# A change to a kernel

A Trainium2 kernel in raw Bass. Each change is traced through the code before it is run; then its result is given, and at the end why.

## The inputs

From the reference program:

~~~python
D_MODEL = 1024
BATCH = 1
SEQ = 1024
DEPTH = 2
DEC_BATCH = 8
DEC_SEQ = 8
PAST_LEN = 1024
PAGE_SIZE = 128
N_A = (DEPTH + 1) // 2
N_C = DEPTH // 2
HD = 64
H_A = (D_MODEL // 2) // HD
KVH = 2
HPG = H_A // KVH
L_CMP = 32
L_SEL = 64
N_SEL = 8
WINDOW = 512
ROPE_THETA = 10000.0
Q_BLOCK = 128
FORCE_BONUS = 1.0e4
NEG_INF = -1.0e30
TINY = 1.0e-30
C_B = D_MODEL // 2
CONV_W = 31
D_C = D_MODEL
POOL_WINDOWS = (2, 4, 8, 16)
N_POOL_GROUPS = 4
G_C = D_C // N_POOL_GROUPS
POOL_HIST = max(POOL_WINDOWS) - 1
D_FF = int(math.ceil(8 * D_MODEL / 3 / 256)) * 256
ALPHA = (2 * DEPTH) ** 0.25
BETA = (8 * DEPTH) ** -0.25
Q_COLS = H_A * HD
KV_COLS = KVH * HD
GATE_COLS = 3 * H_A
IN_A = Q_COLS + 6 * KV_COLS + GATE_COLS + 2 * C_B
OUT_A = Q_COLS + C_B
kernel_name = 'nsa_conformer_pool_deepnorm_step'
~~~

The reference program's inputs, by name, type and shape:

~~~text
x_prompt: float32 [1, 1024, 1024]
x_sample: float32 [8, 8, 1024]
cache_kv: float32 [1, 80, 128, 4, 2, 64]
state_win: float32 [1, 8, 512, 2, 2, 64]
state_conv: float32 [1, 8, 30, 512]
state_pool: float32 [1, 8, 15, 1024]
page_table: int32 [8, 8]
w_in_a: float32 [1, 1024, 2328]
w_cmp_k: float32 [1, 32, 64, 64]
pe_cmp_k: float32 [1, 32, 64]
w_cmp_v: float32 [1, 32, 64, 64]
pe_cmp_v: float32 [1, 32, 64]
conv_w: float32 [1, 31, 512]
conv_b: float32 [1, 512]
conv_ln_g: float32 [1, 512]
conv_ln_b: float32 [1, 512]
w_out_a: float32 [1, 1024, 1024]
w_in_c: float32 [1, 1024, 1024]
w_grp_c: float32 [1, 4, 256, 256]
scale_c: float32 [1, 1024]
w_out_c: float32 [1, 1024, 1024]
ln1_g: float32 [2, 1024]
ln1_b: float32 [2, 1024]
ln2_g: float32 [2, 1024]
ln2_b: float32 [2, 1024]
w1: float32 [2, 1024, 2816]
w3: float32 [2, 1024, 2816]
w2: float32 [2, 2816, 1024]
~~~

## The kernel

This version passes the check below. Parts that the changes do not touch are left out, as marked.

~~~python
from contextlib import ExitStack
import concourse.bass as bass
from concourse import mybir
F32 = mybir.dt.float32
F32R = mybir.dt.float32r
I32 = mybir.dt.int32
ACT = mybir.ActivationFunctionType
ALU = mybir.AluOpType
AX = mybir.AxisListType
P = 128
D = 1024
KT = D // P
NP_TOK = 1024
SB, SS = 8, 8
T = NP_TOK + SB * SS
CH = 364
NCH = 3
TP = CH * NCH
LAST = NP_TOK - 2 * CH
HD, G, R = 64, 2, 4
QT_N = NP_TOK // P
CW = 31
CT = 4
UEP = CW - 1 + NP_TOK
UES = CW - 1 + SS
UEW = UEP + SB * UES
FT = 22
# ... lines 28 to 33 stand in the diff
EPS = 1e-5
SCALE = HD ** -0.5
ALPHA = 4 ** 0.25
# ... lines 37 to 42 left out
IN_ORDER = ["ks", "kw", "gb0", "ga0", "kc", "vc", "vs", "gb1", "ga1", "vw", "gb2", "ga2",
            "q0", "q1", "gb3", "ga3", "q2", "q3", "gl"]
KV_AT = {"kc": 0, "vc": 1, "ks": 2, "vs": 3, "kw": 4, "vw": 5}
N_IN = len(IN_ORDER)
N_FFN = 3 * FT
AT_IN, AT_OUT = 0, N_IN
AT_F0 = AT_OUT + KT
AT_INC = AT_F0 + N_FFN
# ... lines 51 to 54 left out
RING = 3
EARLY = 24
assert N_W % RING == 0 and EARLY % RING == 0
PR_CW, PR_CB, PR_CG, PR_CN = 0, CT * CW, CT * CW + 4, CT * CW + 8
PR_SC = PR_CN + 4
PR_LN = PR_SC + 8
PR_N = PR_LN + 64
# ... lines 62 to 71 left out
SC_N = SC_SIN + NB * (1 + SB) + 3
def build(nc, xT, wst, params, consts, att_c, smp_c, cosT, sinT, pe_t, cw_k, cw_v, hist_c, hist_p, invc,
# ... lines 74 to 76 left out
    def place(name, shape, dt, at):
        return nc.alloc_sbuf_tensor_at(name, shape, dt, offset=at)
    def size(*dims):
        n = 4
        for d in dims:
            n *= d
        return -(-n // 32) * 32
    def region(n):
        at = base[0]
        base[0] += n
        return at
    r_x = region(2 * size(KT, TP))
# ... lines 89 to 93 left out
    XH = place("XH", [P, KT, TP], F32R, r_x)
    XL = place("XL", [P, KT, TP], F32R, r_x + size(KT, TP))
    XHf, XLf = XH[:, :, :].bitcast(F32), XL[:, :, :].bitcast(F32)
    Y = place("Y", [P, KT, TP], F32, r_y)
# ... lines 98 to 101 left out
    CST = place("CST", [P, 3, P], F32, r_c)
    PR = place("PR", [P, PR_N], F32, r_c + size(3 * P))
    ident, ones_d, ones_c = CST[:, 0, :], CST[:, 1, :], CST[:, 2, :]
    QT = place("QT", [P, R, TP], F32, r_y)
    KV4 = place("KV4", [P, 4, TP], F32, r_y + size(R, TP))
    KV2 = place("KV2", [P, 2, TP], F32, r_f)
    CA = place("CA", [P, CT, TP], F32, r_f + size(2, TP))
    r_u = r_f + size(2, TP) + size(CT, TP)
    UE = place("UE", [P, CT, UEW], F32, r_u)
    r_t = r_u + size(CT, UEW)
    COS = place("COS", [P, TP], F32, r_t)
    SIN = place("SIN", [P, TP], F32, r_t + size(TP))
    ROT = place("ROT", [P, TP], F32, r_t + 2 * size(TP))
    SG = place("SG", [P, TP], F32, r_t + 3 * size(TP))
    GT = place("GT", [24, TP], F32, r_t + 3 * size(TP))
    PTAB = place("PTAB", [1, 64], I32, r_t + 4 * size(TP))
# ... lines 118 to 129 stand in the diff
    KVP = [place(f"KVP{i}", [P, 16, 2, P], F32, r_x + i * g_bytes) for i in range(2)]
    KWS = [place(f"KWS{i}", [P, 2, W_HIST], F32, r_x + i * g_bytes + size(16, 256)) for i in range(2)]
# ... lines 132 to 134 left out
    SMC = place("SMC", [P, SC_N], F32, r_x + 2 * g_bytes + size(24, P))
# ... lines 136 to 144 left out
    VBD = scratch("VBD", [P, G, R * HD])
# ... lines 146 to 152 left out
    ST = scratch("ST", [P, 288])
    assert a[0] <= r_t + 3 * size(TP), (a[0], r_t)
    KR = place("KR", [P, 2, NB * (1 + SB)], F32, a[0] - size(288) - size(256) - size(512) - size(1024))
    f = [r_f]
    def ffn_t(name, shape, dt=F32):
        t = place(name, shape, dt, f[0])
        f[0] += size(*shape[1:])
        return t
    HH = ffn_t("HH", [P, 2, TP], F32R)
    HL = ffn_t("HL", [P, 2, TP], F32R)
    HHf = HH[:, :, :].bitcast(F32)
# ... lines 164 to 170 stand in the diff
    SUM = place("SUM", [P, 2, PUW], F32, s_at)
    POUT = place("POUT", [P, KT, 9, PH], F32, s_at + size(2, PUW))
    INV = place("INV", [P, 4, 16], F32, s_at + size(2, PUW) + size(KT, 9, PH))
    assert s_at + size(2, PUW) + size(KT, 9, PH) + 256 <= end
    SQC = place("SQC", [P, CT, CH], F32, pb_at)
    RSC = place("RSC", [P, CH], F32, pb_at + size(CT, CH))
    gsc = nc.dram_tensor("gate_bounce", (SB * SS, 24), F32, kind="Internal").ap()
    with ctx:
        PS = ctx.enter_context(nc.psum_tensor("PS", [P, 8, 512], F32))
        def sem(name):
            return ctx.enter_context(nc.semaphore(name))
        raw_loaded = [sem(f"raw_loaded{i}") for i in range(RING)]
        hi_done, pool_turn = sem("hi_done"), sem("pool_turn")
        w_split = sem("w_split")
        w_free = sem("w_free")
        c_loaded = sem("c_loaded")
# ... lines 187 to 189 left out
        full = {s: sem(f"full_{s}") for s in ("in", "out", "f0", "inc", "grp", "outc", "f1")}
        free = {s: sem(f"free_{s}") for s in ("in", "out", "inc", "grp", "outc")}
        set_free = {s: [sem(f"set_free_{s}_{q}") for q in range(2)] for s in ("f0", "f1")}
# ... lines 193 to 197 left out
        roped = sem("roped")
        gated = sem("gated")
# ... lines 200 to 206 stand in the diff
        job_done = sem("job_done")
        cmp_acc = sem("cmp_acc")
        att_c_loaded = sem("att_c_loaded")
        smp_c_loaded = sem("smp_c_loaded")
# ... lines 211 to 214 left out
        g_out, g_in = sem("g_out"), sem("g_in")
# ... lines 216 to 222 left out
        ms_hi = sem("ms_hi")
        ln_in, ln_mean, ln_cent, ln_sq = sem("ln_in"), sem("ln_mean"), sem("ln_cent"), sem("ln_sq")
# ... lines 225 to 230 stand in the diff
        p_pv, p_mixed = sem("p_pv"), sem("p_mixed")
        p_ot, p_ohi, p_olo = sem("p_ot"), sem("p_ohi"), sem("p_olo")
# ... lines 233 to 237 left out
        y_free = [sem("y_free0"), sem("y_free1")]
# ... lines 239 to 264 left out
        def turns():
# ... lines 266 to 273 left out
            for h in range(2):
                yield [(KR[:, 1, NB * (1 + 4 * h + j):NB * (2 + 4 * h + j)], P, NB) for j in range(4)], \
                    VCS[:, 4 * h:4 * h + 4, :], NB
# ... lines 277 to 282 stand in the diff
            sp.dma_start(PR[:, :], params).then_inc(c_loaded, 16)
            for k in range(KT):
                sp.dma_start(XRAW[:, k, :], xT[k]).then_inc(x_loaded, 16)
            sp.dma_start(COS[:, :], cosT).then_inc(c_loaded, 16)
# ... lines 287 to 291 left out
            def weights(start, n):
                with sp.Fori(0, n // RING) as it:
                    for s in range(RING):
                        sp.wait_ge(w_split, it * RING + start + s + 1)
                        sp.dma_start(RAW[:, s, :], wst[bass.ds(it * RING + start + s, 1), :, :]
                                     .rearrange("a p n -> (a p) n")).then_inc(raw_loaded[s], 16)
            weights(0, EARLY)
# ... lines 299 to 354 stand in the diff
                sp.dma_start(Y[:, k, :], xT[k]).then_inc(x_again, 16)
# ... lines 356 to 369 left out
        def _(pe):
            pe.sem_inc(w_free, RING)
            used = [0]
            def passes(out, w, x, start, stop):
                mm = pe.matmul(out, w[0], x[0], start=start, stop=False)
                if used[0]:
                    mm.then_inc(w_free, used[0])
                    used[0] = 0
                pe.matmul(out, w[1], x[0], start=False, stop=False)
                return pe.matmul(out, w[0], x[1], start=False, stop=stop)
            def weight(s, col):
                return WH[:, s, col:col + P], WL[:, s, col:col + P]
            def tile(n, s, bank_set, st, col=0, ks=range(KT), release=True, chunk_wait=None):
                pe.wait_ge(w_split, n + (1 + RING))
                for c in range(NCH):
                    if chunk_wait:
                        chunk_wait(c)
                    for q, k in enumerate(ks):
                        mm = passes(PS[:, 3 * bank_set + c, 0:CH], weight(s, col + q * P),
                                    (XH[:, k, c * CH:(c + 1) * CH], XL[:, k, c * CH:(c + 1) * CH]),
                                    q == 0, q == len(ks) - 1)
# ... lines 391 to 424 stand in the diff
            def compress(out, w, src):
                for p in range(NB):
# ... lines 427 to 443 stand in the diff
            pe.wait_ge(roped, 6)
            for n, (srcs, _, rows) in enumerate(TURNS):
# ... lines 446 to 462 left out
            for gi in range(4):
# ... lines 464 to 519 left out
                for bb, g, rows, feat, q, at in pairs():
# ... lines 521 to 524 left out
                    mm = pe.matmul(PS[rows, 7, 2 * HD:3 * HD], PTB[0:SS, 0, 4 * P + j:4 * P + j + 32],
                                   VN[:, 0, 2 * gi + bb, feat], start=False, stop=True)
                mm.then_inc(s_pv, 1)
# ... lines 528 to 534 stand in the diff
                feat = slice(g * HD, g * HD + HD)
# ... lines 536 to 603 left out
            pe.wait_ge(p_olo, QT_N)
            pe.wait_ge(p_mixed, 2 * QT_N)
            project("out", AT_OUT, KT)
            def ffn(st, layer, n0):
# ... lines 608 to 620 stand in the diff
                                            (HH[:, q, c * CH:(c + 1) * CH], HL[:, q, c * CH:(c + 1) * CH]),
# ... lines 622 to 628 stand in the diff
                    for q in range(2):
                        hidden(at + (n0 + q), (n0 + 4 + q) % RING, q, it * 2)
# ... lines 631 to 643 stand in the diff
                for m in range(2):
                    pe.wait_ge(free["grp"], 2 * g + m + 1)
                    tile(n, n % RING, m, "grp", col=(g % 2) * 512 + m * 256, ks=range(2 * g, 2 * g + 2),
# ... lines 647 to 656 stand in the diff
                act.sem_inc(s, 2)
            for s in set_free.values():
                act.sem_inc(s[0], 1)
            def banks(s):
# ... lines 661 to 667 stand in the diff
            rots = sgs = 0
            act.wait_ge(hist_loaded, 16 * CT)
            for n, name in enumerate(IN_ORDER):
# ... lines 671 to 696 left out
                elif name == "gl":
                    act.wait_ge(sg_free, CT)
                    act.activation(chunks(GT[0:24, :]), src[0:24], ACT.Sigmoid).then_inc(gl_done, 1)
                    act.wait_ge(gl_done, 1)
                else:
# ... lines 702 to 711 stand in the diff
            act.activation(GN[:, :, :].rearrange("p i n -> p (i n)"), PS[:, 4 + T_GATE % 2, 0:QT_N * 24], ACT.Copy).then_inc(turned_out, 1)
            act.wait_ge(turned, T_VBD + 1)
            act.wait_ge(vbd_zero, 1)
            for g in range(G):
                for r in range(R):
                    ins = act.activation(VBD[32 * r:32 * r + 32, g, r * HD:(r + 1) * HD],
# ... lines 718 to 722 left out
            for gi in range(4):
# ... lines 724 to 732 left out
                for kind in range(2):
# ... lines 734 to 744 left out
                    else:
                        act.wait_ge(s_pv, 3 * gi + 2)
# ... lines 747 to 771 stand in the diff
                i, g, kind, r, k0, nk = units[n]
                if kind == "cmp":
                    act.wait_ge(p_cin, 2 * i + g + 1)
                    act.activation(ST[:, 0:P], ST[:, 0:P], ACT.Exp, scale=SCALE).then_inc(p_cexp, 1)
# ... lines 776 to 778 left out
                at = 208 + 4 * (kind == "sel") + r
# ... lines 780 to 796 left out
            def ffn(st):
                def pair(it, first_pair):
                    for q in range(2):
# ... lines 800 to 808 left out
                        act.activation(HH[:, q, :], HT[:, q, :], ACT.Copy).then_inc(hh_done[q], 1)
                pair(0, True)
                with act.Fori(1, FG) as it:
# ... lines 812 to 821 stand in the diff
            act.dma_start(INV[:, :, :], invc).then_inc(inv_loaded, 16)
# ... lines 823 to 831 left out
                act.sem_inc(free["inc"], 1)
# ... lines 833 to 836 left out
            for m in range(KT):
                act.wait_ge(d_done, 2 * (m + 1))
                act.wait_ge(full["inc"], KT)
                act.activation(XH[:, m, 0:NP_TOK], UP[:, m, PH:PUP], ACT.Copy).then_inc(dh_done, 1)
                act.activation(XH[:, m, NP_TOK:T].rearrange("p (b s) -> p b s", b=SB),
                               UP[:, m, PUP:].rearrange("p (b u) -> p b u", b=SB)[:, :, PH:], ACT.Copy).then_inc(dh_done, 1)
# ... lines 843 to 856 stand in the diff
            def link(ins):
                chain[0] += 1
                ins.then_inc(dv, 1)
                dve.wait_ge(dv, chain[0])
# ... lines 861 to 922 left out
            rope(QT[:, 3, :])
# ... lines 924 to 930 stand in the diff
            link(dve.tensor_copy(QS[:, :, :, :].rearrange("p b r s -> p r b s"),
# ... lines 932 to 940 stand in the diff
                o = q ^ 1
# ... lines 942 to 948 left out
            for gi in range(4):
# ... lines 950 to 992 left out
                for g in range(G):
                    for bb in range(2):
                        at = (2 * gi + bb) * SS
# ... lines 996 to 1029 stand in the diff
            link(dve.memset(XL[:, 0:4, T:TP].bitcast(F32), 0.0))
            def mask(n):
                i, g, kind, r, k0, nk = units[n]
# ... lines 1033 to 1124 left out
            pairs_done = [0]
            def ffn(st):
                def hidden(it, q):
                    dve.wait_ge(full[st], it * 4 + (2 * q + 2))
                    dve.wait_ge(silu_done[q], it + (1 + pairs_done[0]))
                    dve.tensor_tensor(chunks(HT[:, q, :]), chunks(SL[:, :]), banks(1), ALU.mult).then_inc(ht_done[q], 1)
                    dve.wait_ge(ht_done[q], it + (1 + pairs_done[0]))
                    dve.sem_inc(set_free[st][1], 1)
# ... lines 1133 to 1142 stand in the diff
                            if first_time:
                                ins = dve.scalar_tensor_tensor(out=y, in0=y, scalar=ALPHA, in1=acc, op0=ALU.mult, op1=ALU.add)
# ... lines 1145 to 1153 stand in the diff
                def step(it, first_time):
                    hidden(it, 0)
# ... lines 1156 to 1160 left out
                with dve.Fori(2, FG) as it:
                    dve.wait_ge(y_free[0], it * 12 + (1 - 12 + 12 * pairs_done[0]))
                    dve.wait_ge(y_free[1], it * 12 + (1 - 12 + 12 * pairs_done[0]))
# ... lines 1164 to 1180 stand in the diff
            dve.wait_ge(inv_loaded, 16)
            for m in range(KT):
# ... lines 1183 to 1195 left out
            for m in range(KT):
                dve.wait_ge(dh_done, 2 * m + 2)
                link(dve.tensor_tensor(XL[:, m, 0:NP_TOK], UP[:, m, PH:PUP], XHf[:, m, 0:NP_TOK], ALU.subtract))
                dve.tensor_tensor(XL[:, m, NP_TOK:T].rearrange("p (b s) -> p b s", b=SB),
                                  UP[:, m, PUP:].rearrange("p (b u) -> p b u", b=SB)[:, :, PH:],
                                  XHf[:, m, NP_TOK:T].rearrange("p (b s) -> p b s", b=SB), ALU.subtract).then_inc(dl_done, 1)
            for m in range(KT):
                dve.wait_ge(zh_done, m + 1)
                dve.scalar_tensor_tensor(out=chunks(XL[:, m, :]), in0=banks(m % 2), scalar=PR[:, PR_SC + m:PR_SC + m + 1],
# ... lines 1205 to 1214 stand in the diff
    c = {}
    eye = np.eye(P, dtype=f)
# ... lines 1217 to 1285 left out
    rows = np.concatenate([cols[f"q{r}"] for r in range(R)] + [np.arange(512, 1024)])
# ... lines 1287 to 1319 left out
    kvT, conv, pool = o["kvT"], o["convT"], o["poolT"]
# ... lines 1321 to 1342 left out
~~~

## The check

Each version is built for the chip and then run in the instruction-level simulator with its race detector on. The run must end, and the outputs must be finite and agree with the reference within bounds. A version can fail by a data race, a semaphore race, a deadlock, NaN or inf, wrong values, a read of memory that it has not written, or a refusal by the build. The simulator fills memory that was never written with NaN and refuses most reads of bytes that still belong to an earlier tile. The race detector takes semaphore waits and drains, with what follows from them, as order. Queue order serves between TensorE's matmuls and transposes, except in the row-tile case below; on another engine it does not order a compute instruction's write after an earlier compute instruction's read, whatever the distance. It also counts as data races, when nothing orders them, two engines on one PSUM bank and 32-partition quadrant, reads included; two matmuls from different row tiles of one tiling mode into one bank and quadrant; and two Pool instructions in which different Q7 cores both read or both write the same 16 partitions, the cores being counted from each operand's start partition. A wait on an engine's compute instruction covers its earlier compute instructions. Most reads of SBUF or PSUM bytes last written under another tensor's name are refused, padding included.

## Change 1, to the kernel above

~~~diff
--- before.py
+++ after.py
@@ -28,6 +28,8 @@
 FG = FT // 2
 NB = 32
 PAGES = 8
+JOB = 32
+BATCH = 8
 NPOOL = 80
 BIG = 1.0e30
 TINY = 1.0e-30
@@ -118,12 +120,11 @@
     GN = place("GN", [P, QT_N, 24], F32, r_t + 4 * size(TP) + 256)
     GNS = place("GNS", [P, 4, 3], F32, r_t + 4 * size(TP) + 256 + size(QT_N * 24))
     MS = place("MS", [P, R, SB * SS], F32, r_t + 4 * size(TP) + 256 + size(QT_N * 24) + 64)
-    PEC = place("PEC", [P, 2, NB], F32, r_t + 4 * size(TP) + 256 + size(QT_N * 24) + 64 + 1024)
     assert 256 + r_t + 4 * size(TP) + 256 + size(QT_N * 24) + 64 + 1024 <= end
     def kv(name):
         i = KV_AT[name]
         return KV4[:, i, :] if i < 4 else KV2[:, i - 4, :]
-    PG = place("PG", [P, 2, 32, P], F32, r_x)
+    PG = place("PG", [P, 2, JOB, P], F32, r_x)
     CWK = place("CWK", [P, 32, P], F32, r_x + size(64, P))
     CWV = place("CWV", [P, 32, P], F32, r_x + size(96, P))
     g_bytes = size(16, 256) + size(2, 512) + size(2, 512)
@@ -164,7 +165,7 @@
     SL = ffn_t("SL", [P, TP])
     HT = ffn_t("HT", [P, 2, TP])
     SQ = ffn_t("SQ", [P, KT, CH])
-    RS = ffn_t("RS", [P, CH])
+    RS = ffn_t("RS", [P, 2, CH])
     assert f[0] <= end
     UP = place("UP", [P, KT, PUW], F32, r_f)
     s_at = r_f + size(KT, PUW)
@@ -200,7 +201,7 @@
         conv_step = sem("conv_step")
         dv = sem("dv")
         gl_done = sem("gl_done")
-        kv_stored = sem("kv_stored")
+        kv_stored, kc_stored = sem("kv_stored"), sem("kc_stored")
         cw_loaded = [sem("cw_loaded_k"), sem("cw_loaded_v")]
         pg_loaded = [sem("pg_loaded0"), sem("pg_loaded1")]
         pe_loaded, vbd_in = sem("pe_loaded"), sem("vbd_in")
@@ -225,6 +226,7 @@
         ln_var, ln_ve, ln_sqrt, ln_norm, ln_hi, ln_x = (sem("ln_var"), sem("ln_ve"), sem("ln_sqrt"), sem("ln_norm"),
                                                  sem("ln_hi"), sem("ln_x"))
         cv_act = sem("cv_act")
+        wn_scaled, wn_hi, wn_lo, wn_y = sem("wn_scaled"), sem("wn_hi"), sem("wn_lo"), sem("wn_y")
         p_scores, p_masked, p_exp = sem("p_scores"), sem("p_masked"), sem("p_exp")
         p_cin, p_cexp = sem("p_cin"), sem("p_cexp")
         p_t0, p_t1, p_c0, p_c1 = sem("p_t0"), sem("p_t1"), sem("p_c0"), sem("p_c1")
@@ -277,6 +279,16 @@
         TURNS = list(turns())
         T_GATE, T_VBD = len(TURNS), len(TURNS) + 1
         N_TURNS = len(TURNS) + 2
+        def page_loads(eng, job, part):
+            if job >= 2:
+                eng.wait_ge(job_done, job - 1)
+            n, b = JOB // 2, job % 2
+            for i0 in range(0, n, BATCH):
+                at = JOB * b + n * part + i0
+                pages = [eng.value_load(PTAB[0:1, at + i:at + i + 1], min_val=0, max_val=NPOOL - 1) for i in range(BATCH)]
+                for i, page in enumerate(pages):
+                    eng.dma_start(PG[:, b, n * part + i0 + i, :], cache[bass.ds(page, 1), :, job // 2, :]
+                                  .rearrange("a p n -> (a p) n")).then_inc(pg_loaded[b], 16)
         @block.sync
         def _(sp):
             sp.dma_start(CST[:, :, :], consts).then_inc(c_loaded, 16)
@@ -299,56 +311,54 @@
             sp.wait_ge(c_loaded, 5 * 16)
             sp.wait_ge(full["in"], N_IN)
             sp.dma_start(CWK[:, :, :], cw_k).then_inc(cw_loaded[0], 16)
+            sp.dma_start(CWV[:, :, :], cw_v).then_inc(cw_loaded[1], 16)
             for job in range(4):
-                if job >= 2:
-                    sp.wait_ge(job_done, job - 1)
-                kind, half = job // 2, job % 2
-                with sp.Fori(0, 32) as i:
-                    page = sp.value_load(PTAB[0:1, bass.ds(i + 32 * half, 1)], min_val=0, max_val=NPOOL - 1)
-                    sp.dma_start(PG[:, half, bass.ds(i, 1), :].rearrange("p a n -> p (a n)"),
-                                 cache[bass.ds(page, 1), :, kind, :].rearrange("a p n -> (a p) n")
-                                 ).then_inc(pg_loaded[half], 16)
+                page_loads(sp, job, 0)
                 if job == 0:
-                    sp.dma_start(CWV[:, :, :], cw_v).then_inc(cw_loaded[1], 16)
                     sp.wait_ge(gl_done, 1)
                     sp.wait_ge(roped, 6)
-                    for n in range(4):
-                        sp.dma_start(kvT[n], KV4[:, n, :]).then_inc(kv_stored, 16)
                     for n in range(2):
+                        sp.dma_start(kvT[n], KV4[:, n, :]).then_inc(kc_stored, 16)
+                        sp.dma_start(kvT[2 + n], KV4[:, 2 + n, :]).then_inc(kv_stored, 16)
                         sp.dma_start(kvT[4 + n], KV2[:, n, :]).then_inc(kv_stored, 16)
                     sp.dma_start(gsc.rearrange("t n -> n t"), GT[0:24, NP_TOK:T], allow_slow_non_contiguous=True).then_inc(g_out, 16)
-                if job == 1:
-                    sp.wait_ge(gated, CT)
-                    sp.dma_start(convT[:, :, 0, :], UE[:, :, NP_TOK:UEP]).then_inc(kv_stored, 16)
-                    for c in range(CT):
-                        sp.dma_start(convT[:, c, 1:, :], UE[:, c, UEP:].rearrange("p (b u) -> p b u", b=SB)
-                                     [:, :, SS:]).then_inc(kv_stored, 16)
-                    sp.wait_ge(g_out, 16)
-                    rows = gsc.rearrange("(gi bb s) (g r br) -> g r bb s gi br", g=G, r=R, bb=2, s=SS)
-                    for bb in range(2):
-                        for g in range(G):
-                            for r in range(R):
-                                at = 32 * (2 * bb + g) + r * SS
-                                sp.dma_start(GNS[at:at + SS, :, :], rows[g, r, bb]).then_inc(g_in, 16)
+            sp.wait_ge(gated, CT)
+            sp.dma_start(convT[:, :, 0, :], UE[:, :, NP_TOK:UEP]).then_inc(kv_stored, 16)
+            for c in range(CT):
+                sp.dma_start(convT[:, c, 1:, :], UE[:, c, UEP:].rearrange("p (b u) -> p b u", b=SB)
+                             [:, :, SS:]).then_inc(kv_stored, 16)
+            sp.wait_ge(g_out, 16)
+            rows = gsc.rearrange("(gi bb s) (g r br) -> g r bb s gi br", g=G, r=R, bb=2, s=SS)
+            for bb in range(2):
+                for g in range(G):
+                    for r in range(R):
+                        at = 32 * (2 * bb + g) + r * SS
+                        sp.dma_start(GNS[at:at + SS, :, :], rows[g, r, bb]).then_inc(g_in, 16)
             sp.wait_ge(conv_step, 2 * CW * CT)
             sp.wait_ge(roped, 6)
-            sp.wait_ge(kv_stored, 11 * 16)
+            sp.wait_ge(kv_stored, 9 * 16)
             sp.dma_start(ATC[:, :], att_c).then_inc(att_c_loaded, 16)
-            sp.wait_ge(job_done, 4)
-            sp.dma_start(SMC[:, :], smp_c).then_inc(smp_c_loaded, 16)
-            def sample_loads(gi):
+            def sample_pages(gi):
                 b2 = gi % 2
                 with sp.Fori(0, 16) as i:
                     page = sp.value_load(PTAB[0:1, bass.ds(i + 16 * gi, 1)], min_val=0, max_val=NPOOL - 1)
                     sp.dma_start(KVP[b2][:, bass.ds(i, 1), :, :].rearrange("p a k n -> p (a k n)"),
                                  cache[bass.ds(page, 1), :, 2:4, :].rearrange("a p k n -> (a p) (k n)")
                                  ).then_inc(sp_loaded[b2], 16)
+            def sample_windows(gi):
+                b2 = gi % 2
                 sp.dma_start(KWS[b2][:, :, :], swk[2 * gi:2 * gi + 2].rearrange("b p n -> p b n")).then_inc(sp_loaded[b2], 16)
                 sp.dma_start(VWS[b2][:, :, :, :], swv[2 * gi:2 * gi + 2].rearrange("b p k n -> p b k n")).then_inc(sp_loaded[b2], 16)
-            for gi in range(4):
+            sp.wait_ge(job_done, 3)
+            sample_pages(0)
+            sp.wait_ge(job_done, 4)
+            sp.dma_start(SMC[:, :], smp_c).then_inc(smp_c_loaded, 16)
+            sample_windows(0)
+            for gi in range(1, 4):
                 if gi >= 2:
                     sp.wait_ge(s_pv, 3 * (gi - 1))
-                sample_loads(gi)
+                sample_pages(gi)
+                sample_windows(gi)
             sp.dma_start(win_old, win_past).then_inc(stored, 16)
             sp.wait_ge(p_pv, len(units))
             for k in range(KT):
@@ -391,34 +401,64 @@
                 mm.then_inc(full[st], 1)
                 if release:
                     used[0] += 1
-            def project(st, n0, count, chunk_wait=None):
-                loops = (count - 1) // 6
-                done = 0
-                def one(n, s, q, first_wait):
+            def two_tiles(st, n0, L):
+                pe.wait_ge(w_split, n0 + 2 + RING)
+                for c in range(NCH):
+                    pe.wait_ge(wn_lo, KT * (NCH * (L - 1) + c + 1))
+                    for q in range(2):
+                        for k in range(KT):
+                            mm = passes(PS[:, 3 * q + c, 0:CH], weight((n0 + q) % RING, k * P),
+                                        (XH[:, k, c * CH:(c + 1) * CH], XL[:, k, c * CH:(c + 1) * CH]), k == 0, k == KT - 1)
+                        if c == NCH - 1:
+                            mm.then_inc(full[st], 1)
+                used[0] += 2
+            def project(st, n0, count, after_norm=None):
+                def one(n, s, q):
                     pe.wait_ge(free[st], n + 1)
-                    tile(n0 + n, s, q % 2, st, chunk_wait=first_wait)
-                one(0, n0 % RING, 0, chunk_wait)
-                done = 1
-                if loops:
+                    tile(n0 + n, s, q % 2, st)
+                if after_norm:
+                    pe.wait_ge(free[st], 2)
+                    two_tiles(st, n0, after_norm)
+                    done = 2
+                else:
+                    one(0, n0 % RING, 0)
+                    done = 1
+                loops = (count - done) // 6
+                if loops > 1:
+                    first_of = done
                     with pe.Fori(0, loops) as it:
                         for j in range(6):
-                            one(it * 6 + (1 + j), (n0 + 1 + j) % RING, 1 + j, None)
+                            one(it * 6 + (first_of + j), (n0 + first_of + j) % RING, first_of + j)
                     done += 6 * loops
                 for n in range(done, count):
-                    one(n, (n0 + n) % RING, n, None)
-            def layer_norm(L, src, ones, nk, base_n, last_cent):
+                    one(n, (n0 + n) % RING, n)
+            def mean(src, ones, nk, b, c):
+                pe.wait_ge(ln_in, b + c + 1)
+                for k in range(nk):
+                    mm = pe.matmul(PS[:, c, 0:CH], ones, src[:, k, c * CH:(c + 1) * CH], start=(k == 0), stop=(k == nk - 1))
+                mm.then_inc(ln_mean, 1)
+            def var(sq, ones, nk, b, c):
+                pe.wait_ge(ln_sq, b + c + 1)
+                for k in range(nk):
+                    mm = pe.matmul(PS[:, 3 + c, 0:CH], ones, sq[:, k, :], start=(k == 0), stop=(k == nk - 1))
+                mm.then_inc(ln_var, 1)
+            def conv_norm():
                 for c in range(NCH):
-                    pe.wait_ge(ln_in, base_n + c + 1)
-                    for k in range(nk):
-                        mm = pe.matmul(PS[:, c, 0:CH], ones, src[:, k, c * CH:(c + 1) * CH],
-                                       start=(k == 0), stop=(k == nk - 1))
-                    mm.then_inc(ln_mean, 1)
-                sq = SQC if nk == CT else SQ
+                    mean(CA, ones_c, CT, 0, c)
                 for c in range(NCH):
-                    pe.wait_ge(ln_sq, base_n + c + 1)
-                    for k in range(nk):
-                        mm = pe.matmul(PS[:, 3 + c, 0:CH], ones, sq[:, k, :], start=(k == 0), stop=(k == nk - 1))
-                    mm.then_inc(ln_var, 1)
+                    var(SQC, ones_c, CT, 0, c)
+            def wide_mean(L, c):
+                mean(Y, ones_d, KT, NCH * L, c)
+            def wide_var(L, c):
+                var(SQ, ones_d, KT, NCH * L, c)
+            def norm_start(L):
+                wide_mean(L, 0)
+                wide_mean(L, 1)
+                wide_var(L, 0)
+            def norm_rest(L):
+                wide_mean(L, 2)
+                wide_var(L, 1)
+                wide_var(L, 2)
             pe.wait_ge(c_loaded, 5 * 16)
             pe.wait_ge(x_split, KT)
             project("in", AT_IN, N_IN)
@@ -427,17 +467,18 @@
                     mm = pe.matmul(out, w[:, p, :], src(p), start=(p == 0), stop=(p == NB - 1))
                 return mm
             pe.wait_ge(free["in"], 2 + N_IN)
-            for kind in range(2):
+            for job in range(4):
+                kind, half = job // 2, job % 2
                 w = (CWK, CWV)[kind]
                 pe.wait_ge(cw_loaded[kind], 16)
-                pe.wait_ge(pe_loaded, 16)
-                compress(PS[:, kind, 288:289], w, lambda p: PEC[:, kind, p:p + 1])
-                compress(PS[:, kind, 0:NB], w, lambda p: KV4[:, kind, 0:NP_TOK].rearrange("q (n p) -> q n p", p=NB)[:, :, p])
-                for half in range(2):
-                    pe.wait_ge(pg_loaded[half], 32 * 16 * (kind + 1))
-                    mm = compress(PS[:, kind, NB + half * P:NB + (half + 1) * P], w,
-                                  lambda p: PG[:, half, :, :].rearrange("q a (n p) -> q (a n) p", p=NB)[:, :, p])
-                    mm.then_inc(job_done, 1)
+                pe.wait_ge(pg_loaded[half], JOB * 16 * (kind + 1))
+                mm = compress(PS[:, kind, NB + half * P:NB + (half + 1) * P], w,
+                              lambda p: PG[:, half, :, :].rearrange("q a (n p) -> q (a n) p", p=NB)[:, :, p])
+                if half:
+                    pe.wait_ge(pe_loaded, 16 * 2)
+                    mm = compress(PS[:, kind, 288:288 + NB + 1], w,
+                                  lambda p: KV4[:, kind, 0:NP_TOK + NB].rearrange("q (n p) -> q n p", p=NB)[:, :, p])
+                mm.then_inc(job_done, 1)
             def turn_bank(n):
                 return 4 + n % 2
             pe.wait_ge(kr_done, 1)
@@ -528,7 +569,7 @@
                 pe.wait_ge(s_mixed, gi + 1)
                 pe.transpose(PS[0:HD, 5, 128:256], OC[:, 0, 0, :], ident).then_inc(s_outT, 1)
             pe.wait_ge(s_ms, 4)
-            layer_norm(0, CA, ones_c, CT, 0, None)
+            conv_norm()
             def scores(n):
                 i, g, kind, r, k0, nk = units[n]
                 b = 2 * (n % 2)
@@ -608,13 +649,18 @@
                 def hidden(n, s, bank_set, use):
                     pe.wait_ge(set_free[st][bank_set], use + 1)
                     tile(n, s, bank_set, st)
-                def second(n, s, it):
+                def second(n, s, it, last=False):
                     pe.wait_ge(w_split, n + (2 + RING))
                     for q in range(2):
                         pe.wait_ge(hl_done[q], it + layer * FG)
-                    for m in range(KT):
-                        for c in range(NCH):
-                            e = m * NCH + c
+                    order = [(m, c) for c in range(NCH) for m in range(KT)] if last else \
+                        [(m, c) for m in range(KT) for c in range(NCH)]
+                    for e, (m, c) in enumerate(order):
+                            if last and e == KT + 2:
+                                wide_mean(2 * layer + 2, 0)
+                            if last and e == 2 * KT + 2:
+                                wide_mean(2 * layer + 2, 1)
+                                wide_var(2 * layer + 2, 0)
                             pe.wait_ge(y_free[e % 2], it * 12 + (e // 2 - 12 + 1 + 12 * FG * layer))
                             for q in range(2):
                                 mm = passes(PS[:, 6 + e % 2, 0:CH], weight((s + q) % RING, m * P),
@@ -622,7 +668,10 @@
                                             q == 0, q == 1)
                             mm.then_inc(y_full[e % 2], 1)
                     used[0] += 2
-                for q in range(4):
+                for q in range(2):
+                    pe.wait_ge(set_free[st][q], 1)
+                two_tiles(st, n0, 2 * layer + 1)
+                for q in range(2, 4):
                     hidden(n0 + q, (n0 + q) % RING, q % 2, q // 2)
                 with pe.Fori(1, FG) as it:
                     at = 6 * it - 2
@@ -631,13 +680,12 @@
                     second(at + (n0 + 2), (n0 + 6) % RING, it)
                     for q in range(2):
                         hidden(at + (n0 + 4 + q), (n0 + 8 + q) % RING, q, it * 2 + 1)
-                second(n0 + N_FFN - 2, (n0 + N_FFN - 2) % RING, FG)
-            layer_norm(1, Y, ones_d, KT, 3, None)
-            pe.wait_ge(ln_x, 6)
+                second(n0 + N_FFN - 2, (n0 + N_FFN - 2) % RING, FG, last=True)
+                norm_rest(2 * layer + 2)
+            norm_start(1)
+            norm_rest(1)
             ffn("f0", 0, AT_F0)
-            layer_norm(2, Y, ones_d, KT, 6, None)
-            pe.wait_ge(ln_x, 9)
-            project("inc", AT_INC, KT)
+            project("inc", AT_INC, KT, after_norm=2)
             for g in range(4):
                 n = AT_GRP + g // 2
                 pe.wait_ge(dl_done, 8)
@@ -647,10 +695,9 @@
                          release=(g % 2 == 1 and m == 1))
             pe.wait_ge(zl_done, 8)
             project("outc", AT_OUTC, KT)
-            layer_norm(3, Y, ones_d, KT, 9, None)
-            pe.wait_ge(ln_x, 12)
+            norm_start(3)
+            norm_rest(3)
             ffn("f1", 1, AT_F1)
-            layer_norm(4, Y, ones_d, KT, 12, None)
         @block.scalar
         def _(act):
             for s in free.values():
@@ -661,7 +708,6 @@
                 return PS[:, 3 * s:3 * s + 3, 0:CH]
             def chunks(ap):
                 return ap.rearrange("p (c t) -> p c t", c=NCH)
-            act.dma_start(PEC[:, :, :], pe_t).then_inc(pe_loaded, 16)
             for k in range(KT):
                 act.wait_ge(x_loaded, 16 * KT)
                 act.activation(XH[:, k, :], XRAW[:, k, :], ACT.Copy).then_inc(x_hi, 1)
@@ -702,10 +748,18 @@
                     act.activation(chunks(kv(name)), src, ACT.Copy).then_inc(kv_evac, 1)
                     act.wait_ge(kv_evac, {"kc": 1, "vc": 2, "vs": 3, "vw": 4}[name])
                 act.sem_inc(free["in"], 1)
+            act.wait_ge(full["in"], N_IN)
+            act.wait_ge(c_loaded, 5 * 16)
+            for job in range(4):
+                page_loads(act, job, 1)
+                if job == 1:
+                    act.wait_ge(kc_stored, 16 * 2)
+                    for kind in range(2):
+                        act.dma_start(KV4[:, kind, NP_TOK:NP_TOK + NB], pe_t[:, kind]).then_inc(pe_loaded, 16)
             for n, (srcs, dst, rows) in enumerate(TURNS):
                 act.wait_ge(turned, n + 1)
                 if n == 0:
-                    act.wait_ge(kv_stored, 11 * 16)
+                    act.wait_ge(kv_stored, 9 * 16)
                     act.wait_ge(job_done, 4)
                 act.activation(dst, PS[0:rows, 4 + n % 2, 0:4 * P].rearrange("p (j t) -> p j t", j=4), ACT.Copy).then_inc(turned_out, 1)
             act.wait_ge(turned, T_GATE + 1)
@@ -747,25 +801,61 @@
                         move([(PTB[:, 0, 0:4 * P], PS[:, 6, 0:4 * P])])
                         move([(PTB[:, 1, 0:4 * P], PS[:, 6, 0:4 * P])])
                         move([(PTB[0:SS, 0, 4 * P:5 * P], PS[0:SS, 6, 0:P])])
-            def layer_norm(L, src, nk, base_n, split=True):
-                sq, rs = (SQC, RSC) if nk == CT else (SQ, RS)
+            def conv_norm():
                 for c in range(NCH):
-                    act.wait_ge(ln_cent, base_n + c + 1)
-                    if base_n + c and c:
-                        act.wait_ge(ln_var, base_n + c)
-                    act.activation(sq[:, 0:nk, :], src[:, :, c * CH:(c + 1) * CH], ACT.Square).then_inc(ln_sq, 1)
+                    act.wait_ge(ln_cent, c + 1)
+                    if c:
+                        act.wait_ge(ln_var, c)
+                    act.activation(SQC[:, :, :], CA[:, :, c * CH:(c + 1) * CH], ACT.Square).then_inc(ln_sq, 1)
                 for c in range(NCH):
-                    act.wait_ge(ln_ve, base_n + c + 1)
-                    act.activation(rs[:, :], rs[:, :], ACT.Sqrt).then_inc(ln_sqrt, 1)
-                    if nk == CT:
-                        act.wait_ge(ln_norm, base_n + c + 1)
-                        act.activation(src[:, :, c * CH:(c + 1) * CH], src[:, :, c * CH:(c + 1) * CH], ACT.Silu).then_inc(cv_act, 1)
-                        act.wait_ge(cv_act, c + 1)
-                        act.activation(XH[:, 4:8, c * CH:(c + 1) * CH], src[:, :, c * CH:(c + 1) * CH], ACT.Copy).then_inc(ln_hi, 1)
-                    elif split:
-                        act.wait_ge(ln_norm, base_n + c + 1)
-                        act.activation(XH[:, :, c * CH:(c + 1) * CH], src[:, :, c * CH:(c + 1) * CH], ACT.Copy).then_inc(ln_hi, 1)
-            layer_norm(0, CA, CT, 0)
+                    x = CA[:, :, c * CH:(c + 1) * CH]
+                    act.wait_ge(ln_ve, c + 1)
+                    act.activation(RSC[:, :], RSC[:, :], ACT.Sqrt).then_inc(ln_sqrt, 1)
+                    act.wait_ge(ln_norm, c + 1)
+                    act.activation(x, x, ACT.Silu).then_inc(cv_act, 1)
+                    act.wait_ge(cv_act, c + 1)
+                    act.activation(XH[:, 4:8, c * CH:(c + 1) * CH], x, ACT.Copy).then_inc(ln_hi, 1)
+            def wide_norm(L, g_at, last=False):
+                b = NCH * L
+                bias = PR_LN + g_at + KT
+                def square(c):
+                    act.wait_ge(ln_cent, b + c + 1)
+                    act.wait_ge(ln_var, b + c)
+                    act.activation(SQ[:, :, :], Y[:, :, c * CH:(c + 1) * CH], ACT.Square).then_inc(ln_sq, 1)
+                def root(c):
+                    act.wait_ge(ln_ve, b + c + 1)
+                    act.activation(RS[:, c % 2, :], RS[:, c % 2, :], ACT.Sqrt).then_inc(ln_sqrt, 1)
+                def high(c):
+                    for k in range(KT):
+                        act.wait_ge(wn_scaled, KT * (b - NCH + c) + k + 1)
+                        act.activation(XH[:, k, c * CH:(c + 1) * CH], Y[:, k, c * CH:(c + 1) * CH], ACT.Identity,
+                                       bias=PR[:, bias + k:bias + k + 1]).then_inc(wn_hi, 1)
+                def whole(c):
+                    for k in range(KT):
+                        act.wait_ge(wn_scaled if last else wn_lo, KT * ((b - NCH) + c) + k + 1)
+                        y = Y[:, k, c * CH:(c + 1) * CH]
+                        act.activation(y, y, ACT.Identity, bias=PR[:, bias + k:bias + k + 1]).then_inc(wn_y, 1)
+                square(0)
+                square(1)
+                root(0)
+                if last:
+                    square(2)
+                    whole(0)
+                    root(1)
+                    whole(1)
+                    root(2)
+                    whole(2)
+                    return
+                high(0)
+                square(2)
+                root(1)
+                whole(0)
+                high(1)
+                root(2)
+                whole(1)
+                high(2)
+                whole(2)
+            conv_norm()
             act.wait_ge(s_ms, 4)
             act.activation(XH[:, 0:4, NP_TOK:T], MS[:, :, :], ACT.Copy).then_inc(ms_hi, 1)
             def exps(n):
@@ -812,10 +902,10 @@
                     pair(it, False)
                 ht_base[0] += FG
             ht_base = [0]
-            layer_norm(1, Y, KT, 3)
+            wide_norm(1, 0)
             ffn("f0")
-            layer_norm(2, Y, KT, 6)
-            act.wait_ge(ln_x, 9)
+            wide_norm(2, 16)
+            act.wait_ge(wn_lo, KT * NCH * 2)
             for m in range(KT):
                 act.dma_start(UP[:, m, PUP:].rearrange("p (b u) -> p b u", b=SB)[:, :, 0:PH],
                               hist_p[:, m]).then_inc(hp_loaded, 16)
@@ -843,14 +933,14 @@
             for m in range(KT):
                 act.wait_ge(full["grp"], 2 * (m // 2) + 2)
                 act.activation(chunks(XH[:, m, :]), banks(m % 2), ACT.Identity, scale=PR[:, PR_SC + m:PR_SC + m + 1]).then_inc(zh_done, 1)
-            layer_norm(3, Y, KT, 9)
+            wide_norm(3, 32)
             ffn("f1")
-            layer_norm(4, Y, KT, 12, split=False)
+            wide_norm(4, 48, last=True)
             for c in range(NCH):
-                act.wait_ge(ln_norm, 12 + c + 1)
+                act.wait_ge(wn_y, KT * (3 * NCH + c + 1))
                 act.dma_start(yT[:, :, c * CH:(c + 1) * CH], Y[:, :, c * CH:(c + 1) * CH]).then_inc(stored, 16)
             act.wait_ge(stored, 16 * (1 + 1 + NCH))
-            act.wait_ge(kv_stored, 11 * 16)
+            act.wait_ge(kv_stored, 9 * 16)
         @block.vector
         def _(dve):
             chain = [0]
@@ -924,7 +1014,7 @@
             conv(3, range(8, CW))
             dve.wait_ge(conv_step, 2 * CW * CT)
             dve.wait_ge(job_done, 4)
-            dve.wait_ge(kv_stored, 11 * 16)
+            dve.wait_ge(kv_stored, 9 * 16)
             dve.wait_ge(smp_c_loaded, 16)
             dve.wait_ge(att_c_loaded, 16)
             dve.memset(VBD[:, :, :], 0.0).then_inc(vbd_zero, 1)
@@ -932,9 +1022,11 @@
                                  QT[:, :, NP_TOK:T].rearrange("p r (b s) -> p r b s", b=SB)))
             nkc = NB * (1 + SB)
             for kind in range(2):
-                link(dve.tensor_copy(ST[:, 250 + kind:251 + kind], PS[:, kind, nkc:nkc + 1]))
+                link(dve.tensor_copy(ST[:, 250 + kind:251 + kind], PS[:, kind, nkc + NB:nkc + NB + 1]))
             for kind in range(2):
-                link(dve.tensor_scalar(KR[:, kind, :], PS[:, kind, 0:nkc], ST[:, 250 + kind:251 + kind], None, ALU.add))
+                bias = ST[:, 250 + kind:251 + kind]
+                link(dve.tensor_scalar(KR[:, kind, 0:NB], PS[:, kind, nkc:nkc + NB], bias, None, ALU.add))
+                link(dve.tensor_scalar(KR[:, kind, NB:nkc], PS[:, kind, NB:nkc], bias, None, ALU.add))
             dve.sem_inc(kr_done, 1)
             rotc = PB[:, 0, 0:nkc]
             for q in range(4):
@@ -996,34 +1088,68 @@
                         src = PS[0:HD, 5, 128 + 32 * (2 * bb + g):128 + 32 * (2 * bb + g) + 32]
                         link(dve.tensor_copy(MS[g * HD:(g + 1) * HD, :, at:at + SS], src.rearrange("p (r s) -> p r s", r=R)))
                 dve.sem_inc(s_ms, 1)
-            def layer_norm(L, src, nk, base_n, pg, pb, split=True):
-                sq, rs = (SQC, RSC) if nk == CT else (SQ, RS)
+            def centre(x, nk, b, c):
+                dve.wait_ge(ln_mean, b + c + 1)
+                mean = PS[:, c:c + 1, 0:CH].to_broadcast([P, nk, CH])
+                dve.tensor_tensor(x, x, mean, ALU.subtract).then_inc(ln_cent, 1)
+            def conv_norm():
                 for c in range(NCH):
-                    x = src[:, :, c * CH:(c + 1) * CH]
-                    dve.wait_ge(ln_mean, base_n + c + 1)
-                    mean = PS[:, c:c + 1, 0:CH].to_broadcast([P, nk, CH])
-                    dve.tensor_tensor(x, x, mean, ALU.subtract).then_inc(ln_cent, 1)
+                    centre(CA[:, :, c * CH:(c + 1) * CH], CT, 0, c)
                 for c in range(NCH):
-                    x = src[:, :, c * CH:(c + 1) * CH]
-                    dve.wait_ge(ln_var, base_n + c + 1)
-                    dve.tensor_scalar(rs[:, :], PS[:, 3 + c, 0:CH], EPS, None, ALU.add).then_inc(ln_ve, 1)
-                    dve.wait_ge(ln_sqrt, base_n + c + 1)
-                    link(dve.reciprocal(rs[:, :], rs[:, :]))
-                    dve.wait_ge(ln_cent, base_n + c + 1)
-                    link(dve.tensor_tensor(x, x, rs[:, None, :].to_broadcast([P, nk, CH]), ALU.mult))
-                    for k in range(nk):
-                        ins = dve.tensor_scalar(x[:, k, :], x[:, k, :], PR[:, pg + k:pg + k + 1], PR[:, pb + k:pb + k + 1], ALU.mult, ALU.add)
-                        ins.then_inc(dv, 1)
-                    chain[0] += nk
+                    x = CA[:, :, c * CH:(c + 1) * CH]
+                    dve.wait_ge(ln_var, c + 1)
+                    dve.tensor_scalar(RSC[:, :], PS[:, 3 + c, 0:CH], EPS, None, ALU.add).then_inc(ln_ve, 1)
+                    dve.wait_ge(ln_sqrt, c + 1)
+                    link(dve.reciprocal(RSC[:, :], RSC[:, :]))
+                    dve.wait_ge(ln_cent, c + 1)
+                    link(dve.tensor_tensor(x, x, RSC[:, None, :].to_broadcast([P, CT, CH]), ALU.mult))
+                    for k in range(CT):
+                        dve.tensor_scalar(x[:, k, :], x[:, k, :], PR[:, PR_CG + k:PR_CG + k + 1], PR[:, PR_CN + k:PR_CN + k + 1],
+                                          ALU.mult, ALU.add).then_inc(dv, 1)
+                    chain[0] += CT
                     dve.wait_ge(dv, chain[0])
                     dve.sem_inc(ln_norm, 1)
-                    if split:
-                        dve.wait_ge(ln_hi, base_n + c + 1)
-                        k0 = 4 if nk == CT else 0
-                        dve.tensor_tensor(XL[:, k0:, c * CH:(c + 1) * CH], x, XHf[:, k0:, c * CH:(c + 1) * CH], ALU.subtract).then_inc(ln_x, 1)
+                    dve.wait_ge(ln_hi, c + 1)
+                    dve.tensor_tensor(XL[:, 4:, c * CH:(c + 1) * CH], x, XHf[:, 4:, c * CH:(c + 1) * CH], ALU.subtract).then_inc(ln_x, 1)
+            def wide_centre(L, c):
+                centre(Y[:, :, c * CH:(c + 1) * CH], KT, NCH * L, c)
+            def wide_norm(L, g_at, started=False, last=False):
+                b = NCH * L
+                gain, bias = PR_LN + g_at, PR_LN + g_at + KT
+                def plus_eps(c):
+                    dve.wait_ge(ln_var, b + c + 1)
+                    dve.tensor_scalar(RS[:, c % 2, :], PS[:, 3 + c, 0:CH], EPS, None, ALU.add).then_inc(ln_ve, 1)
+                def scale(c):
+                    dve.wait_ge(ln_sqrt, b + c + 1)
+                    link(dve.reciprocal(RS[:, c % 2, :], RS[:, c % 2, :]))
+                    dve.wait_ge(ln_cent, b + c + 1)
+                    for k in range(KT):
+                        y = Y[:, k, c * CH:(c + 1) * CH]
+                        dve.scalar_tensor_tensor(out=y, in0=y, scalar=PR[:, gain + k:gain + k + 1], in1=RS[:, c % 2, :],
+                                                 op0=ALU.mult, op1=ALU.mult).then_inc(wn_scaled, 1)
+                def low(c):
+                    dve.wait_ge(wn_scaled, KT * (b - NCH + c + 1))
+                    for k in range(KT):
+                        at = slice(c * CH, (c + 1) * CH)
+                        dve.wait_ge(wn_hi, KT * (b - NCH + c) + k + 1)
+                        dve.scalar_tensor_tensor(out=XL[:, k, at], in0=Y[:, k, at], scalar=PR[:, bias + k:bias + k + 1],
+                                                 in1=XHf[:, k, at], op0=ALU.add, op1=ALU.subtract).then_inc(wn_lo, 1)
+                if not started:
+                    wide_centre(L, 0)
+                    wide_centre(L, 1)
+                plus_eps(0)
+                scale(0)
+                wide_centre(L, 2)
+                for c in range(NCH):
+                    if c + 1 < NCH:
+                        plus_eps(c + 1)
+                    if not last:
+                        low(c)
+                    if c + 1 < NCH:
+                        scale(c + 1)
             dve.wait_ge(s_exp, 8)
             dve.sem_inc(ln_in, NCH)
-            layer_norm(0, CA, CT, 0, PR_CG, PR_CN)
+            conv_norm()
             dve.wait_ge(ms_hi, 1)
             link(dve.tensor_tensor(XL[:, 0:4, NP_TOK:T], MS[:, :, :], XHf[:, 0:4, NP_TOK:T], ALU.subtract))
             link(dve.memset(XH[:, 0:4, T:TP].bitcast(F32), 0.0))
@@ -1133,10 +1259,14 @@
                 def low(it, q):
                     dve.wait_ge(hh_done[q], it + (1 + pairs_done[0]))
                     dve.tensor_tensor(HL[:, q, :], HT[:, q, :], HHf[:, q, :], ALU.subtract).then_inc(hl_done[q], 1)
-                def sums(it, first_time):
-                    for m in range(KT):
-                        for c in range(NCH):
-                            e = m * NCH + c
+                def sums(it, first_time, last=False):
+                    order = [(m, c) for c in range(NCH) for m in range(KT)] if last else \
+                        [(m, c) for m in range(KT) for c in range(NCH)]
+                    if first_time:
+                        dve.wait_ge(wn_y, KT * NCH * (2 * (pairs_done[0] // FG) + 1))
+                    for e, (m, c) in enumerate(order):
+                            if last and e in (KT + 2, 2 * KT + 2):
+                                wide_centre(L, c - 1)
                             y = Y[:, m, c * CH:(c + 1) * CH]
                             acc = PS[:, 6 + e % 2, 0:CH]
                             dve.wait_ge(y_full[e % 2], it * 12 + (e // 2 - 12 + 1 + 12 * pairs_done[0]))
@@ -1145,9 +1275,10 @@
                             else:
                                 ins = dve.tensor_tensor(y, y, acc, ALU.add)
                             ins.then_inc(y_free[e % 2], 1)
-                def last_sums():
-                    for q in range(2):
-                        dve.wait_ge(y_free[q], 1 + 12 * (FG + pairs_done[0]))
+                            if last and m == KT - 1:
+                                for q in range(2):
+                                    dve.wait_ge(y_free[q], 1 + 12 * (FG - 1 + pairs_done[0]) + (KT // 2) * (c + 1))
+                                dve.sem_inc(ln_in, 1)
                 for q in range(2):
                     hidden(0, q)
                     low(0, q)
@@ -1164,17 +1295,16 @@
                     step(it, False)
                 for q in range(2):
                     dve.wait_ge(y_free[q], 1 + 12 * (FG - 1 + pairs_done[0]))
-                sums(FG, False)
-                last_sums()
+                L = 2 * (pairs_done[0] // FG) + 2
+                sums(FG, False, last=True)
                 pairs_done[0] += FG
-                dve.sem_inc(ln_in, NCH)
             for q in range(2):
                 dve.sem_inc(y_free[q], 1)
             dve.wait_ge(x_again, 16 * KT)
             residual("out", 1)
-            layer_norm(1, Y, KT, 3, PR_LN, PR_LN + 8)
+            wide_norm(1, 0)
             ffn("f0")
-            layer_norm(2, Y, KT, 6, PR_LN + 16, PR_LN + 24)
+            wide_norm(2, 16, started=True)
             dve.memset(UP[:, :, 0:PH], 0.0).then_inc(up_zero, 1)
             dve.wait_ge(up_zero, 1)
             dve.wait_ge(hp_loaded, 16 * KT)
@@ -1205,10 +1335,11 @@
                                          in1=chunks(XHf[:, m, :]), op0=ALU.mult, op1=ALU.subtract).then_inc(zl_done, 1)
                 dve.wait_ge(zl_done, m + 1)
                 dve.sem_inc(free["grp"], 1)
+            dve.wait_ge(wn_y, KT * NCH * 2)
             residual("outc", 3)
-            layer_norm(3, Y, KT, 9, PR_LN + 32, PR_LN + 40)
+            wide_norm(3, 32)
             ffn("f1")
-            layer_norm(4, Y, KT, 12, PR_LN + 48, PR_LN + 56, split=False)
+            wide_norm(4, 48, started=True, last=True)
 def constants():
     import numpy as np
     f = np.float32
~~~

### Trace

1. Hunks in order.
- `JOB = 32`, `BATCH = 8` are added.
- `PEC` is dropped; `PG` keeps its shape.
- `RS` grows to [P, 2, CH].
- New semaphores: `kc_stored`, `wn_scaled`, `wn_hi`, `wn_lo`, `wn_y`.
- `page_loads`: 16 pages per job and engine into `PG`, on `pg_loaded[b]`.
- SP: CWV load earlier; `kvT[0:2]` stores on `kc_stored`; `kv_stored` target 9·16; `sample_pages(0)` after `job_done` 3.
- PE: `two_tiles`, new `project`, `mean`/`var` on banks 0-2 and 3-5.
- PE: four compress jobs; the prompt and pe compress goes to columns 288:321.
- PE ffn: chunk-major last `second` with mean and var inserted.
- ACT: second half of the pages, `pe_t` into `KV4[:, kind, 1024:1056]`, `wide_norm`, stores on `wn_y`.
- DVE: `KR` from the new columns, `wide_norm`, `ln_in` per chunk, waits on `wn_y`.

2. `pg_loaded[b]`: SP and ACT each add 16·16, together 512 = `JOB * 16` per job. Jobs 2 and 3 are issued after `job_done` ≥ 1 and 2, so the wait at 512 cannot be filled by later DMAs. `PTAB` index for b=1, part 1 ends at 32+16+8+7 = 63, inside [1, 64]. Whether eight `value_load` registers per batch fit, the Trainium skill does not say.

3. `kv_stored`: two stores for each n in 0..1 give 4, `convT` gives 1+4; total 9. `kc_stored` gives 2. `gated` is now awaited after job 3's loads, which need `job_done` ≥ 2. Job 1 has half=1, so it does need `pe_loaded` 32. ACT issues those DMAs after `kc_stored` 32, which SP posts after `gl_done` and `roped` 6. ACT has finished its evacuation loop by then, so no cycle appears in the printed lines.

4. `pe_t` overwrites `KV4[:, kind, 1024:1056]`, the sample tokens' kc and vc. The store that reads them is covered by `act.wait_ge(kc_stored, 16 * 2)`. PE reads 33 blocks, 0:1056, after `pe_loaded` 32. Block 32 lands in column 320 = `nkc + NB`, the prompt in 288:320 = `nkc:nkc + NB`, as DVE reads. Three groups share bank `kind` with disjoint columns and run one after another, so each `start` clears only finished groups' bits. Other readers of these KV4 columns would be in lines left out.

5. `sample_pages(0)` after `job_done` 3: `KVP[0]` covers 16·2·128·4 = 16384 bytes from `r_x`, equal to `PG[:, 0]` (32·128·4). Job 2 is the last reader of `PG[:, 0]`; job 3 reads `PG[:, 1]`, `CWV`, `KV4`. `KWS[0]` at `r_x`+16384 lies on `PG[:, 1]` and loads after `job_done` 4. Closed.

6. `wide_norm` L=1 (b=3): `mean` c waits `ln_in` 4+c, `centre` waits `ln_mean`, `square(c)` waits `ln_cent` 4+c and `ln_var` 3+c, which frees `SQ`. `plus_eps(2)` writes `RS[:, 0]`, last read by `scale(0)` on DVE; `low(0)` waits `wn_scaled` 8 before it. `whole(c)` waits `wn_lo`, so `Y` is rewritten after `low` read it. DVE order is eps0, scale0, centre2, eps1, low0, scale1, eps2, low1, scale2, low2. ACT's `square(2)` needs centre2 and var1, and var1 needs only square1 and mean2. No cycle.

7. `two_tiles` for f0: chunk c writes banks c and 3+c after `wn_lo` 8(c+1). `low(c)` follows `centre(c)` and `plus_eps(c)` on DVE, so the wait covers both PSUM reads. Bank 3 is written while `plus_eps(2)` reads bank 5: different banks. `full` is raised twice, `used` by 2. The wait `w_split ≥ n0+5` was needed before by `second` in the same form. `set_free[q]` ≥ 1 is waited for on both sets; the `hidden` calls for q=2,3 use 1, as before.

8. Last `second`, e=0..23 chunk-major. DVE raises `ln_in` at e=7, 15, 23 after `y_free[q]` ≥ 121+4(c+1): four adds per parity per chunk, ending at 133, the old `last_sums` value. PE at e=10 runs `wide_mean(2, 0)` on bank 0 with `ln_in` 7. Are banks 0-5 free? PE waited `hl_done[q]` at FG, which follows `hh_done`, `ht_done` and `silu_done` of the last pair. DVE at e=10 centres chunk 0, finished at e=7. At e=18 var0 needs square0, which ACT reaches after its ffn loop. `wide_centre(L, 2)` follows its own `ln_mean` wait. `L` is bound before the last `sums`. Closed by those waits.

9. First `sums` waits `wn_y` 24 (f0) and 72 (f1): `wn_y` counts 24 per L, so L=1 and L=3 are complete. `residual("outc")` waits 48 for L=2. The final store waits 8(9+c+1) = 80, 88, 96, matching `whole(c)` of L=4.

10. L=2 into `project("inc", after_norm=2)`: `two_tiles` waits `wn_lo` 8(3+c+1) = 32, 40, 48. count 8, done 2, loops 1, so tiles 2..7 unroll with set n % 2. "out" and "outc": loops 1, unrolled from 1. "in": 18//6 = 3 loops, done 19. `free[st]` ≥ 2 is met by the initial `sem_inc(s, 2)`.

11. `UP` at `r_f` aliases `HH`, `HL`, `SL`, `HT` and part of `SQ`; `RS` lies under `SUM`. ACT's `hist_p` DMAs wait `wn_lo` 48, which covers `scale(2)`, the last `RS` read, and through `ln_var` the last `SQ` read. DVE's `memset(UP[:, :, 0:PH])` follows `low(2)` with no wait of its own. `low(2)` waited `wn_scaled` 48, so all `RS` reads are done; `low` itself touches `XL`, `Y`, `XHf` and `PR` only. The reciprocal is linked. ACT's remaining `whole(2)` touches `Y`. No overlap is left open.

12. Same-engine neighbours on ACT: `square(c)` reads `Y` chunk c, later `whole(c)` writes it; ordered through `ln_sq`, `ln_var`, `plus_eps`, `scale`, `wn_scaled`. `root(2)` on `RS[:, 0]` waits `ln_ve`. `high(c)` writes `XH`, last read by PE tiles covered through `ln_mean`. `high` reads `Y[k]` while `scale` writes later k only. L=4 with `last`: `plus_eps(2)` writes `RS[:, 0]`, read by `scale(0)`, and `low(0)` is skipped, so the `wn_scaled` wait is absent. Is the write ordered otherwise? Between them DVE runs centre2, eps1, then `scale(1)` with `link(dve.reciprocal(...))`: a wait on a later DVE instruction, which covers `scale(0)`. Also `ln_var` 15 follows centre2. Closed.

13. Operands: Identity with a [P,1] bias into F32R `XH` has the form of the `zh_done` line, which has a [P,1] scale instead; `scalar_tensor_tensor` inputs all start at partition 0. Values: XH = round(y+bias), XL = (y+bias)−XH, Y = y+bias. `conv_norm` keeps counts 1..3; `ln_hi`, `ln_norm` are now used only there. `RS` grows by 1456 bytes; `end` is not printed.

14. Weighing: no printed line gives a certain fault. Open possibilities are registers for the 128 unrolled `value_load`s, the `pe_t` host layout, and waits in lines left out. The riskiest new access is the `pe_t` DMA over `KV4[:, kind, 1024:1056]`, closed by `act.wait_ge(kc_stored, 16 * 2)` and `pe.wait_ge(pe_loaded, 16 * 2)`. The version should pass, with a race or build refusal as the residual risk.

Verdict before the run: it passes the check (chance of passing: 62 in 100).

### Result

The version deadlocked.

~~~text
DeadlockException: Deadlock detected!
simulate(): machine quiescent with 12 timeline(s) still parked — deadlock:
  Core 0: PL waits for PE, PE waits for PL.
  The program has branches, so an instruction said to be still to come may never run.
  Core 0: PL is stuck at I-1385 (EventSemaphore, just before kernel.py:375): w_free (Sem106) is 94 and must be >= 95. PE I-6617 (Matmult, kernel.py:384) would add 2, but comes 1 instruction after I-6616, where PE is stuck; 25 more instructions would add to it.
  Core 0: PE is stuck at I-6616 (EventSemaphore, just before kernel.py:384): w_split (Sem105) is 97 and must be >= 98. PL I-1380 (TensorTensor, kernel.py:377) adds 1 on each pass of its loop, and PL is stuck in that loop at I-1385; 2 more instructions would add to it.
  Core 0: SP is stuck at I-15886 (FusedRegOps, just before kernel.py:308): w
~~~

## Trying a fix

PE waits for `w_split` 98 and sees 97; Pool waits for `w_free` 95 and sees 94. `AT_INC` is 19 + 8 + 66 = 93, so 98 is `n0 + 2 + RING` in `two_tiles` for "inc". The last `second` of f0 leaves `used[0]` at 2. That release rides on the next `passes` matmul, I-6617; `mean` and `var` call `pe.matmul` directly and carry none. So `w_free` is 3 + 91 = 94, while tile 94 likely needs 95, and that matmul stands behind the wait for tile 94. Step 7 compared only the form of the wait. At f0 and f1 only one tile is pending, which suffices. A repair can let tile 93's first matmul post the release before tile 94 is awaited. Splitting the wait inside `two_tiles` keeps the chunk order and serves all callers. The message is cut at SP.

~~~diff
--- before.py
+++ after.py
@@ -403,8 +403,9 @@
                     used[0] += 1
             def two_tiles(st, n0, L):
-                pe.wait_ge(w_split, n0 + 2 + RING)
                 for c in range(NCH):
                     pe.wait_ge(wn_lo, KT * (NCH * (L - 1) + c + 1))
                     for q in range(2):
+                        if c == 0:
+                            pe.wait_ge(w_split, n0 + q + 1 + RING)
                         for k in range(KT):
                             mm = passes(PS[:, 3 * q + c, 0:CH], weight((n0 + q) % RING, k * P),
~~~

The first wait is now 97, which is already met. The first matmul adds 2, `w_free` becomes 96, Pool can split tile 94 and `w_split` reaches 98 before the second tile is read. Totals of `w_free`, `used[0]` and `full` stay as they were, and later chunks read tiles already awaited. The risk is a fault hidden behind this stop: the pooling part, f1 and the last norm have not been reached, and some of their waits are left out. Chance of passing: 77 in 100.

The patched version passed the check.

The run confirms that tile 93's first matmul can post the pending release before tile 94 is awaited, and that no fault hidden behind the stop fails the check; the patched version was not run on a chip. The patch cures the fault: it splits one wait in two and puts the halves later, adds no order and keeps the chunk-major pair and its overlap with the norm. That tile 94 needs 95 was worded as likely, since Pool's lines are left out; the message fits it.

## Why change 1 failed

The rule comes from the code: with `RING = 3` slots, weights used but not yet returned plus weights newly awaited must not exceed 3. In the kernel before the change, `tile` awaited one weight here, so 2 + 1 fitted. The Trainium skill, "PSUM — Partial Sum Buffer", states that matmuls complete in program order, so a release on a later matmul covers the earlier reads. The cycle holds on every schedule, so a chip would hang too (not run).

The trace in hindsight. Step 7 closed on precedent: "The wait `w_split ≥ n0+5` was needed before by `second` in the same form." It looked at f0, where the wait can be met, but it never counted the unreturned slots, so its result could not be carried to "inc". Step 10 visited `project("inc", after_norm=2)` but checked only `wn_lo`, `free[st]` and the loop counts; there the sum is 2 + 2 = 4, above `RING`. The printed `passes`, the `used[0] += 2` in `second` and the `% RING` slots point to this without Pool's lines. Step 1 listed neither `w_split` nor `w_free` for that hunk, and step 14's "no printed line gives a certain fault" is false, as is its conclusion that the version should pass. The patched version keeps the `pe_t` DMA that step 14 ranked riskiest.

To carry over. When a change makes a consumer wait for more ring slots at once, or hold back more releases for a later instruction, count at every call site the used slots whose release is not issued before the wait, and add the slots newly awaited. The sum must not exceed the ring depth.
